# A change to a kernel

A Trainium2 kernel in Tile. Each change is traced through the code before it is run; then its result is given, and at the end why.

## The inputs

From the reference program:

~~~python
D_MODEL = 1024
BATCH = 1
SEQ = 256
DEPTH = 2
BLOCK = 128
EPS = 1e-6
NEG = -1e30
MLA_HEADS = 8
MLA_Q_RANK = 256
MLA_KV_RANK = 128
MLA_NOPE = 64
MLA_ROPE = 32
MLA_V = 64
MLA_WIDTH = MLA_HEADS * MLA_V
ROPE_THETA = 10000.0
SWA_HEADS = 8
SWA_KV_HEADS = 2
SWA_GROUP = SWA_HEADS // SWA_KV_HEADS
SWA_HEAD_DIM = 64
SWA_WINDOW = 128
SWA_WIDTH = SWA_HEADS * SWA_HEAD_DIM
SWA_KV_WIDTH = SWA_KV_HEADS * SWA_HEAD_DIM
DIFF_HEADS = 4
DIFF_HEAD_DIM = 64
DIFF_WIDTH = DIFF_HEADS * 2 * DIFF_HEAD_DIM
REL_BUCKETS = 32
REL_MAX_DIST = 128
REL_HEADS = SWA_HEADS + DIFF_HEADS
N_BRANCH = 3
IN_SPLITS = (MLA_Q_RANK, MLA_KV_RANK, MLA_ROPE, MLA_WIDTH,
             SWA_WIDTH, SWA_KV_WIDTH, SWA_KV_WIDTH, SWA_WIDTH,
             DIFF_WIDTH, DIFF_WIDTH, DIFF_WIDTH, DIFF_WIDTH,
             N_BRANCH * D_MODEL)
IN_COLS = sum(IN_SPLITS)
DEPTH_2 = 1
GRID_W = 64
CTX_LEN = 256
NA_HEAD_DIM = 64
N_NA_HEADS = (D_MODEL // 2) // NA_HEAD_DIM
NA_WIN_H = 8
NA_WIN_W = 16
def setup_inputs(seed=0):
    out = dict(first_inputs(seed))
    for name, value in second_inputs(seed + 1).items():
        if name != "x":
            out[name + "_2"] = value
    return out
def setup_inputs(seed=0):
    import zlib
    import numpy as np
    out = dict(_drawn_inputs(seed))
    spreads = {}
    factors = {'g_q': 2.696, 'sink': 8.0, 'g_post2_2': 4.34, 'na_rpb_2': 7.704}
    for name, (base, spread) in spreads.items():
        noise = np.random.default_rng([zlib.crc32(name.encode()), seed]).standard_normal(out[name].shape)
        drawn = base * np.exp(spread * noise) if base else spread * noise
        out[name] = jnp.asarray(drawn.astype(out[name].dtype))
    for name, factor in factors.items():
        out[name] = (out[name] * factor).astype(out[name].dtype)
    return out
~~~

## The kernel

This version passes the check below. Parts that the changes do not touch are left out, as marked.

~~~python
import math
from contextlib import ExitStack
import numpy as np
import concourse.bass as bass
import concourse.tile as tile
from concourse import mybir
from concourse._compat import with_exitstack
F32 = mybir.dt.float32
F32R = mybir.dt.float32r
U32 = mybir.dt.uint32
AF = mybir.ActivationFunctionType
ALU = mybir.AluOpType
AX = mybir.AxisListType
PSUM = bass.MemoryType.PSUM
P = 128
S = 256
D = 1024
KC = D // P
EPS = 1e-6
NEG = -1e30
HID = 2752
E = 16
CAP = 32
SL = 704
RAW = 1024
NRAW = 5
NSPL = 3
POOL_EVERY = 2
NL = 5
NW2 = 5
NW3 = 4
STAGE = None
def _fm(w, c0, n):
    return w[:, c0:c0 + n].reshape(-1, P, n).transpose(1, 0, 2).reshape(P, -1)
def _tm(w, k0, k1, c0, n):
    return w[k0 * P:k1 * P, c0:c0 + n].reshape(k1 - k0, P, n).transpose(1, 0, 2).reshape(P, -1)
def _tiles1(l, w_ada, w_in, w_uq, w_ukv, w_o, w_out):
    out = []
    def add(key, n, fn):
        out.append(((l,) + key, n, fn))
# ... lines 41 to 45 left out
    def uq(k):
        w = w_uq[l]
        r = w.reshape(256, 8, 96)[:, :, 64:96].reshape(256, 8, 2, 16)[:, :, ::-1].reshape(256, 256)
        return np.concatenate([w, r], axis=1)[k * P:(k + 1) * P]
# ... lines 50 to 52 left out
    def fm(name, c0, nt, perm=False):
        for i in range(nt):
            if perm:
                def mk(i=i):
                    w = w_in[l][:, c0:c0 + 512].reshape(D, 2, 4, 64).transpose(0, 2, 1, 3).reshape(D, 512)
                    return _fm(w, i * P, P)
            else:
                def mk(i=i):
                    return _fm(w_in[l], c0 + i * P, P)
            add((name, i), 1024, mk)
    def tm(name, c0):
        for h in range(4):
            add((name, h), 1024, lambda h=h: _tm(w_in[l], 2 * h, 2 * h + 2, c0, 512))
    fm("za", 416, 4)
    fm("qb", 928, 4, True)
    fm("kvb", 1440, 2)
    fm("zb", 1696, 4)
# ... lines 70 to 82 left out
FM2 = (("qn", 0), ("kn", 512), ("qh", 1536), ("zf", 2048), ("zb", 2560))
TM2 = (("vn", 1024), ("ih", 3072), ("gh", 3584))
def _tiles2(w_mod, w_in, w_out, w_router):
    out = []
    def add(key, n, fn):
        out.append((("m",) + key, n, fn))
# ... lines 89 to 102 left out
def _all_tiles(a=None):
    g = (lambda n: a[n]) if a is not None else (lambda n: None)
    t = []
    for l in range(2):
        t += _tiles1(l, g("w_ada"), g("w_in"), g("w_uq"), g("w_ukv"),
                     (g("w_o_mla"), g("w_o_swa"), g("w_o_diff")), g("w_out"))
    one = (lambda n: a[n][0]) if a is not None else (lambda n: None)
    t += _tiles2(one("w_mod_2"), one("w_in_2"), one("w_out_2"), one("w_router_2"))
    return t
def _offsets():
    off, o = {}, 0
    for key, n, _ in _all_tiles():
        off[key] = (o, n)
        o += n * P
    return off, o
def _pack_weights(a):
    off, tot = _offsets()
    flat = np.empty(tot, np.float32)
    for key, n, fn in _all_tiles(a):
        o, _ = off[key]
        flat[o:o + n * P] = np.ascontiguousarray(fn()).reshape(-1)
    return flat
WD_MAIN = 10 * 4 * 512
WD_ROW = WD_MAIN + 1536
# ... lines 127 to 141 left out
COLS = (("c", 8), ("c2", 8), ("cctx", 8), ("b_ada", 48), ("g_pre", 16), ("g_post", 16), ("g_q", 4), ("g_kv", 2),
        ("g_sub", 2), ("b_mod", 48), ("g_pre1", 8), ("g_post1", 8), ("g_pre2", 8), ("g_post2", 8), ("hgn", 1),
        ("lb", 8))
def _col_offsets():
    off, o = {}, 0
    for n, w in COLS:
        off[n] = (o, o + w)
        o += w
    return off, o
def _pack_cols(a):
    src = dict(c=a["c"], c2=a["c_2"], cctx=a["c_ctx_2"], b_ada=a["b_ada"], g_pre=a["g_pre"], g_post=a["g_post"],
               g_q=a["g_q"], g_kv=a["g_kv"], g_sub=a["g_sub"], b_mod=a["b_mod_2"], g_pre1=a["g_pre1_2"],
               g_post1=a["g_post1_2"], g_pre2=a["g_pre2_2"], g_post2=a["g_post2_2"], hgn=a["hg_norm_2"],
               lb=a["hg_lb_logits_2"])
    return np.ascontiguousarray(np.concatenate([np.asarray(src[n]).reshape(-1, P).T for n, _ in COLS], axis=1))
def _pack_rows(a):
    return np.ascontiguousarray(np.concatenate([np.asarray(a[n]).reshape(-1) for n in
                                                ("sink", "lam_q1", "lam_k1", "lam_q2", "lam_k2")])[None, :])
def _t5_bucket(rel):
    bounds = (1, 2, 3, 4, 5, 6, 7, 8, 12, 16, 23, 32, 46, 64, 91)
    n = np.abs(rel)
    return np.where(rel > 0, 16, 0) + np.searchsorted(np.array(bounds), n, side="right")
CST = (("ident", 128), ("tokid", 2))
# ... lines 165 to 167 left out
CSTS = (CST, CST1, CST2, CST3)
def _cst_offsets(cst=CST):
    off, o = {}, 0
    for n, w in cst:
        off[n] = (o, o + w)
        o += w
    return off, o
# ... lines 175 to 201 left out
    same = (p[:, None] // 32) == (p[None, :] // 32)
# ... lines 203 to 218 left out
    def __init__(self, hi, lo):
        self.hi, self.lo = hi, lo
    def __getitem__(self, i):
        return Op(self.hi[i], self.lo[i])
    def r(self, pat, **kw):
        return Op(self.hi.rearrange(pat, **kw), self.lo.rearrange(pat, **kw))
# ... lines 225 to 230 left out
)
LAYOUT2 = (
    (("f0", 512), ("f1", 512), ("qh", 512), ("kk0", 512), ("kk0", 512)),
    (("sp0", 1024), ("sp1", 1024), ("kpT0", 512)),
    (("kk1", 512), ("kk1", 512), ("qd0", 512), ("qd0", 512), ("d1s0", 512)),
    (("qd1", 512), ("qd1", 512), ("d1s1", 512), ("kp0", 512), ("kp1", 512)),
    (("ihx", 1024), ("am0", 512), ("am1", 512), ("kpT1", 512)),
)
class Carve:
    def __init__(self, big, pool, layout):
        self.big, self.pool, self.places, self.turn = big, pool, {}, {}
        for c, row in enumerate(layout):
            o = 0
            for tag, n in row:
                self.places.setdefault(tag, []).append((c, o, n))
                o += n
            assert o <= HID
    def tile(self, shape, dt, name=None, tag=None, bufs=None):
        if tag not in self.places:
            return self.pool.tile(shape, dt, name=name, tag=tag, bufs=bufs)
        k = self.turn.get(tag, 0)
        self.turn[tag] = k + 1
        c, o, n = self.places[tag][k % len(self.places[tag])]
        size = math.prod(shape[1:])
        assert size <= n and shape[0] == P
        v = self.big[c][:, o:o + size]
        if dt != F32:
            v = v.bitcast(dt)
        if len(shape) == 2:
            return v
        d = "abcd"[:len(shape) - 1]
        return v.rearrange("p (%s) -> p %s" % (" ".join(d), " ".join(d)), **dict(zip(d, shape[1:])))
@with_exitstack
def tile_kernel(ctx, tc, x_d, ctx_d, wf_d, wg_d, wu_d, wd_d, cols_d, rows_d, relb_d, rpb_d, cst_d, cst1_d, cst2_d, cst3_d, out_d):
    nc = tc.nc
    OFF, _ = _offsets()
    CO, ncol = _col_offsets()
    KO = {}
    for g in CSTS:
        KO.update(_cst_offsets(g)[0])
    persist = ctx.enter_context(tc.tile_pool(name="persist", bufs=1))
    small = ctx.enter_context(tc.tile_pool(name="small", bufs=4))
    mw1 = ctx.enter_context(tc.tile_pool(name="mw1", bufs=NL))
    t1 = ctx.enter_context(ExitStack())
    right = t1.enter_context(ExitStack())
    wr = right.enter_context(tc.tile_pool(name="wr", bufs=NRAW, side="right"))
    ws = right.enter_context(tc.tile_pool(name="ws", bufs=NSPL, side="right"))
    mid = right.enter_context(tc.tile_pool(name="mid", bufs=1, side="right"))
    left = t1.enter_context(ExitStack())
    wA = left.enter_context(tc.tile_pool(name="wA", bufs=1))
    pmm = ctx.enter_context(tc.tile_pool(name="pmm", bufs=3, space=PSUM))
    psc = ctx.enter_context(tc.tile_pool(name="psc", bufs=3, space=PSUM))
    ptp = ctx.enter_context(tc.tile_pool(name="ptp", bufs=2, space=PSUM))
    cols = persist.tile([P, ncol], F32, name="cols")
    nc.sync.dma_start(cols, cols_d)
    X = persist.tile([P, 2, D], F32, name="X")
    cst = persist.tile([P, P + 2], F32, name="cst")
    nc.sync.dma_start(cst, cst_d)
    ident = cst[:, 0:P]
    big = [mw1.tile([P, HID], F32, name="big%d" % i, tag="mw") for i in range(NL)]
    w1 = Carve(big, wA, LAYOUT1)
    cst1 = w1.tile([P, 640], F32, name="cst1", tag="cst1")
    def K(t, n):
        return t[:, KO[n][0]:KO[n][1]]
    def col(n, a=0, b=None):
        o0, o1 = CO[n]
        return cols[:, o0 + a:(o1 if b is None else o0 + b)]
    mhalf = persist.tile([P, 16], F32, name="mhalf")
    nc.vector.memset(mhalf, -0.5)
    ones = persist.tile([P, 1], F32, name="ones")
    nc.vector.memset(ones, 1.0)
    cnt = {"n": 0}
    def uid(s):
        cnt["n"] += 1
        return "%s_%d" % (s, cnt["n"])
    def st(n, nm="s", dt=F32, p=P):
        return small.tile([p, n], dt, name=uid(nm), tag="%s%d" % (nm, n))
    def dump(src):
        nc.sync.dma_start(out_d.rearrange("o (t p) d -> p (o t) d", p=P), src)
    def mm(ps, a, b, start, stop):
        nc.tensor.matmul(ps, a.hi, b.hi, start=start, stop=False)
        nc.tensor.matmul(ps, a.hi, b.lo, start=False, stop=False)
        nc.tensor.matmul(ps, a.lo, b.hi, start=False, stop=stop)
    def f32mm(ps, a, b, start=True, stop=True):
        nc.tensor.matmul(ps, a, b, start=start, stop=stop)
    def rstd(ss, n, scale=1.0, nm="rs"):
        w = ss.shape[1]
        v = st(w, nm)
        nc.vector.tensor_scalar(v, ss, scale / n, EPS, ALU.mult, ALU.add)
        nc.gpsimd.tensor_tensor(v, v, mhalf[:ss.shape[0], :w], ALU.pow)
        return v
    def ps_of(pool, tag):
        def f():
            return pool.tile([P, 512], F32, name=uid(tag), tag=tag)
        return f
    ps_mm, ps_sc, ps_tp = ps_of(pmm, "mm"), ps_of(psc, "sc"), ps_of(ptp, "tp")
    def load_raw(key):
        o, n = OFF[key]
        t = wr.tile([P, RAW], F32, name=uid("w"), tag="w")
        nc.sync.dma_start(t[:, :n], bass.AP(wf_d.tensor, wf_d.offset + o, [[n, P], [1, n]]))
        return t[:, :n]
    def split_to(dst, src):
        nc.scalar.copy(dst.hi, src)
        nc.vector.tensor_tensor(dst.lo, src, dst.hi.bitcast(F32), ALU.subtract)
    later = []
    def step():
        if later:
            if next(later[0], None) is None:
                later.pop(0)
                step()
    def W(key):
        cnt["w"] = cnt.get("w", 0) + 1
        if cnt["w"] % 2:
            step()
        t = load_raw(key)
        n = t.shape[1]
        hi = ws.tile([P, RAW], F32R, name=uid("wh"), tag="wh")[:, :n]
        lo = ws.tile([P, RAW], F32R, name=uid("wl"), tag="wl")[:, :n]
        nc.scalar.copy(hi, t)
        eng = nc.gpsimd if POOL_EVERY and cnt["w"] % POOL_EVERY == 0 else nc.vector
        eng.tensor_tensor(lo, t, hi.bitcast(F32), ALU.subtract)
        return Op(hi, lo)
    def fm_alloc(pool, tag, n, bufs=2):
        out = []
        for i in range(n // 4):
            hi = pool.tile([P, 4, S], F32R, name=uid(tag), tag=tag + "h", bufs=bufs)
            lo = pool.tile([P, 4, S], F32R, name=uid(tag), tag=tag + "l", bufs=bufs)
            out += [Op(hi[:, j], lo[:, j]) for j in range(4)]
        return out
    def silu_cols(src, n):
        th = st(n, "sc")
        nc.scalar.activation(th, src, AF.Tanh, scale=0.5)
        nc.vector.tensor_scalar(th, th, 1.0, 0.5, ALU.add, ALU.mult)
        r = persist.tile([P, n], F32, name=uid("silc"))
        nc.vector.tensor_tensor(r, th, src, ALU.mult)
        return r
# ... lines 367 to 369 left out
    def mod_group(keys, jobs):
        accs = [w1.tile([P, D], F32, name=uid("macc"), tag="macc", bufs=2) for _ in jobs]
        for k, key in enumerate(keys):
            yield True
            w = load_raw(key)
            for (c, _, _), acc in zip(jobs, accs):
                if k == 0:
                    nc.vector.tensor_scalar(acc, w, c[:, 0:1], None, ALU.mult)
                else:
                    nc.vector.scalar_tensor_tensor(acc, w, c[:, k:k + 1], acc, ALU.mult, ALU.add)
        for (_, out, bias), acc in zip(jobs, accs):
            tp = ps_tp()
            for i in range(8):
                f32mm(tp[:, i:i + 1], acc[:, i * P:(i + 1) * P], ones)
            nc.vector.tensor_tensor(out, tp[:, 0:8], bias, ALU.add)
    def bcast_row(src, dst):
        for hf in range(2):
            tp = ps_tp()
            for i in range(4):
                f32mm(tp[:, i * P:(i + 1) * P], src[:, 4 * hf + i:4 * hf + i + 1].to_broadcast([P, P]), ident)
            nc.vector.tensor_copy(dst[:, hf * 512:(hf + 1) * 512], tp)
    modv = [persist.tile([P, 24], F32, name="mod%d" % l) for l in range(2)]
    m2 = persist.tile([P, 48], F32, name="m2")
    mc = persist.tile([P, 16], F32, name="mc")
    def mods1(l, q):
        return mod_group([(l, "ada", q, k) for k in range(8)],
                  [(cact, modv[l][:, 8 * q:8 * q + 8], col("b_ada", 24 * l + 8 * q, 24 * l + 8 * q + 8))])
    def mods2(q):
        jobs = [(cact2, m2[:, 8 * q:8 * q + 8], col("b_mod", 8 * q, 8 * q + 8))]
        if q < 2:
            jobs.append((cactc, mc[:, 8 * q:8 * q + 8], col("b_mod", 8 * q, 8 * q + 8)))
        return mod_group([("m", "mod", q, k) for k in range(8)], jobs)
    def normalise(src, xn):
        ss = st(2, "ss")
        nc.scalar.activation(xn[:, 0], src[:, 0], AF.Square, accum_out=ss[:, 0:1])
        nc.vector.tensor_tensor_reduce(xn[:, 1], src[:, 1], src[:, 1], 1.0, 0.0, ALU.mult, ALU.add, accum_out=ss[:, 1:2])
        r = rstd(ss, D)
        nc.vector.tensor_scalar(xn[:, 0], src[:, 0], r[:, 0:1], None, ALU.mult)
        nc.scalar.mul(xn[:, 1], src[:, 1], r[:, 1:2])
    def transposed(xn, a, b, dst, pool):
        for i in range(0, KC, 2):
            tp = ps_tp()
            for j in range(2):
                for t in range(2):
                    nc.tensor.transpose(tp[:, j * S + t * P:j * S + (t + 1) * P], xn[:, t, (i + j) * P:(i + j + 1) * P],
                                        ident)
            for j in range(2):
                k = i + j
                s = tp[:, j * S:(j + 1) * S]
                f = pool.tile([P, S], F32, name=uid("h32"), tag="h32", bufs=2)
                nc.scalar.activation(dst[k].hi, s, AF.Identity, bias=b[:, k:k + 1], scale=a[:, k:k + 1])
                nc.vector.tensor_scalar(f, s, a[:, k:k + 1], b[:, k:k + 1], ALU.mult, ALU.add)
                nc.vector.tensor_tensor(dst[k].lo, f, dst[k].hi.bitcast(F32), ALU.subtract)
    def fm_proj(keys, hT, emit):
        for i in range(0, len(keys), 2):
            o = ps_mm()
            for j in range(2):
                w = W(keys[i + j]).r("p (k c) -> p k c", k=KC)
                for k in range(KC):
                    mm(o[:, j * S:(j + 1) * S], w[:, k], hT[k], k == 0, k == KC - 1)
            emit(i // 2, o.rearrange("p (j s) -> p j s", j=2))
    def tm_proj(keys, n, hT, emit):
        o = [ps_mm(), ps_mm()]
        for h, key in enumerate(keys):
            w = W(key).r("p (k c) -> p k c", k=2)
            for t in range(2):
                for k in range(2):
                    kk = 2 * h + k
                    mm(o[t][:, :n], hT[kk][:, t * P:(t + 1) * P], w[:, k], kk == 0, kk == KC - 1)
        for t in range(2):
            emit(t, o[t][:, :n])
    def ks(name, n, pre):
        return [pre + (name, i) for i in range(n)]
    def silu2(dst, ps):
        nc.scalar.activation(dst, ps, AF.Tanh, scale=0.5)
        nc.vector.scalar_tensor_tensor(dst, dst, 1.0, ps, ALU.add, ALU.mult)
    def finish():
        while later:
            step()
    nc.sync.dma_start(X, x_d.rearrange("o (t p) d -> p (o t) d", p=P))
    xn0 = wA.tile([P, 2, D], F32, name="xn0", tag="xn")
# ... lines 451 to 454 left out
    trow = nc.dram_tensor("rel_rows", [12, 512], F32, kind="Internal").ap()
    def rel_rows():
        relb = w1.tile([P, 12], F32, name="relb", tag="relb")
        nc.vector.memset(relb[32:33, 0:8], NEG)
        nc.vector.memset(relb[32:33, 8:12], 0.0)
        nc.sync.dma_start(relb[0:32], relb_d)
        onehot = w1.tile([P, 512], F32, name="onehot", tag="og")
        nc.sync.dma_start(onehot, cst1_d[:, 640:1152])
        tps = ps_tp()
        f32mm(tps[:12], relb[:33], onehot[:33])
        tsb = w1.tile([P, 512], F32, name="tsb", tag="rp")
        nc.vector.tensor_copy(tsb[:12], tps[:12])
        nc.sync.dma_start(trow, tsb[:12])
    def rel_tile(h):
        t = w1.tile([P, 384], F32, name=uid("rel"), tag="rel", bufs=2)
        nc.sync.dma_start(t, bass.AP(trow.tensor, trow.offset + h * 512, [[1, P], [1, 384]]))
        return t
    sink = persist.tile([P, 16], F32, name="sink")
    lam = persist.tile([P, 2], F32, name="lam")
    lam_init = [0.8 - 0.6 * math.exp(-0.3 * l) for l in range(2)]
    def lambdas():
        nc.sync.dma_start(sink, rows_d[:, 0:16].to_broadcast([P, 16]))
        rows = w1.tile([P, 512], F32, name="rows", tag="og")
# ... lines 478 to 490 left out
    def back(a):
        d = [list(x) for x in a.ap]
        return bass.AP(a.tensor, a.offset + (d[-1][1] - 1) * d[-1][0], d[:-1] + [[-d[-1][0], d[-1][1]]])
    def tiles_back(a):
        return back(a.rearrange("p j (t q) -> p (j t) q", t=2))
    def softmax_rows(sc, bias, sinkcol, half):
        mx = st(2, "mx")
        if bias is not None:
            for t in range(2):
                nc.vector.tensor_tensor_reduce(sc[:, t], sc[:, t], bias[:, (1 - t) * P:(1 - t) * P + S], 1.0, -3e38,
                                               ALU.add, ALU.max, accum_out=mx[:, t:t + 1])
        else:
# ... lines 503 to 509 left out
        p = w1.tile([P, 2, S], F32, name=uid("p"), tag="p", bufs=3)
        for t in range(2):
            nc.scalar.activation(p[:, t], sc[:, t], AF.Exp, bias=nm[:, t:t + 1], accum_out=sm[:, t:t + 1])
        if sinkcol is not None:
            es = st(2, "es")
            nc.scalar.activation(es, nm, AF.Exp, bias=sinkcol)
            nc.vector.tensor_tensor(sm, sm, es, ALU.add)
        r = st(2, "r")
# ... lines 518 to 521 left out
    def transpose_p(p, rev):
        tp = ps_tp()
        for kt in range(2):
            for t in range(2):
                nc.tensor.transpose(tp[:, kt * S + t * P:kt * S + (t + 1) * P], p[:, t, kt * P:(kt + 1) * P], ident)
        PT = w1.tile([P, 2, S], F32, name=uid("PT"), tag="PT", bufs=2)
        dst = PT.rearrange("p k (t q) -> p (k t) q", t=2)
        nc.scalar.copy(back(dst) if rev else dst, tp.rearrange("p (x q) -> p x q", x=4))
        return PT
    def layer1(l, xn, after_tok, before_out):
        L = (l,)
        md = modv[l]
        A = st(8, "modA")
        nc.vector.scalar_tensor_tensor(A, md[:, 8:16], 1.0, col("g_pre", 8 * l, 8 * l + 8), ALU.add, ALU.mult)
        B = md[:, 0:8]
        if xn is None:
            xn = w1.tile([P, 2, D], F32, name=uid("xn"), tag="xn")
# ... lines 539 to 541 left out
        cqT = w1.tile([P, 2, S], F32, name=uid("cqT"), tag="cqT")
        ckvT = w1.tile([P, S], F32, name=uid("ckvT"), tag="ckvT")
        ps_kr = ps_sc()
        def on_tok(t, ps):
            ss = st(2, "ss")
            u = w1.tile([P, 416], F32, name=uid("tok"), tag="tok", bufs=2)
# ... lines 548 to 559 left out
            nc.scalar.mul(u[:, 256:384], ps[:, 256:384], r[:, 1:2])
            tp = ps_tp()
            for i in range(3):
                nc.tensor.transpose(tp[:, i * P:(i + 1) * P], u[:, i * P:(i + 1) * P], ident)
# ... lines 564 to 570 left out
        def gate_fm(name):
            z = w1.tile([P, 4, S], F32, name=uid("z"), tag="z", bufs=2)
            def on(i, ps):
                silu2(z[:, 2 * i:2 * i + 2], ps)
            fm_proj(ks(name, 4, L), hT, on)
            return z
        za = gate_fm("za")
        qm = w1.tile([P, 8, S], F32, name=uid("qm"), tag="qm")[:96]
        km = w1.tile([P, 8, S], F32, name=uid("km"), tag="km")[:96]
        vm = w1.tile([P, 2, 512], F32, name=uid("vm"), tag="v", bufs=2)
# ... lines 581 to 586 left out
        for g in range(4):
# ... lines 588 to 597 left out
            tmp = w1.tile([P, 2, S], F32, name=uid("rp"), tag="rp")[:96]
# ... lines 599 to 613 left out
        def attend(pair, qk, bias, sinkcols, v_of, z, oT):
# ... lines 615 to 629 left out
            f = w1.tile([P, S], F32, name=uid("o32"), tag="o32", bufs=2)
# ... lines 631 to 636 left out
        y = w1.tile([P, KC, S], F32, name=uid("y"), tag="qm")
        def gate_cols(b, i):
            g = w1.tile([P, 2, S], F32, name=uid("g"), tag="g", bufs=4)
            def on(_, ps):
                nc.scalar.activation(g, ps, AF.Tanh, scale=0.5)
            fm_proj([L + ("g%d" % b, 2 * i + j) for j in range(2)], hT, on)
            return g
# ... lines 644 to 660 left out
        qb = w1.tile([P, 4, S], F32, name=uid("qb"), tag="q", bufs=2)
        kb = w1.tile([P, S], F32, name=uid("kb"), tag="kb")
        vb = w1.tile([P, 2, P], F32, name=uid("vb"), tag="vb")
        def on_qb(i, ps):
            nc.scalar.mul(tiles_back(qb[:, 2 * i:2 * i + 2]), ps.rearrange("p j (t q) -> p (j t) q", t=2), 0.125)
        fm_proj(ks("qb", 4, L), hT, on_qb)
        def on_kvb(i, ps):
            nc.scalar.copy(kb, ps[:, 0])
            u = w1.tile([P, S], F32, name=uid("vbT"), tag="vbT")
            nc.vector.tensor_copy(u, ps[:, 1])
            tp = ps_tp()
            for t in range(2):
                nc.tensor.transpose(tp[:, t * P:(t + 1) * P], u[:, t * P:(t + 1) * P], ident)
            nc.vector.tensor_copy(vb, tp[:, 0:S].rearrange("p (t c) -> p t c", t=2))
# ... lines 675 to 679 left out
            def qk(j, pr=pr):
                h = 2 * pr + j
                g = h // 4
                return qb[64 * g:64 * g + 64, h % 4], kb[64 * g:64 * g + 64]
# ... lines 684 to 687 left out
        qc = w1.tile([P, 4, S], F32, name=uid("qc"), tag="q", bufs=2)
        kz = w1.tile([P, 2, 4 * S], F32, name=uid("kz"), tag="km")
        kc = kz[:, 0].rearrange("p (k s) -> p k s", k=4)
        def on_qc(i, ps):
            nc.scalar.mul(tiles_back(qc[:, 2 * i:2 * i + 2]), ps.rearrange("p j (t q) -> p (j t) q", t=2), 0.125)
        fm_proj(ks("qc", 4, L), hT, on_qc)
        def on_kc(i, ps):
            nc.vector.tensor_copy(kc[:, 2 * i:2 * i + 2], ps)
        fm_proj(ks("kc", 4, L), hT, on_kc)
        vc = w1.tile([P, 2, 512], F32, name=uid("vc"), tag="v", bufs=2)
        def on_vc(t, ps):
            nc.vector.tensor_copy(vc[:, t], ps)
        tm_proj(ks("vc", 4, L), 512, hT, on_vc)
        zc = kz[:, 1].rearrange("p (t c) -> p t c", t=2)
        def on_zc(t, ps):
            silu2(zc[:, t], ps)
# ... lines 704 to 707 left out
        ocs = w1.tile([P, 2, 512], F32, name=uid("ocs"), tag="z", bufs=2)
        for h in range(4):
            bias = rel_tile(8 + h)
            scs = [ps_sc().rearrange("p (t s) -> p t s", t=2) for _ in range(2)]
            for t in range(2):
                for j in range(2):
                    f32mm(scs[j][:, t], qc[64 * j:64 * j + 64, h, t * P:(t + 1) * P], kc[64 * j:64 * j + 64, h])
            (p0, r0), (p1, r1) = [softmax_rows(scs[j], bias, None, False) for j in range(2)]
            nc.vector.tensor_scalar(r1, r1, lam[:, l:l + 1], None, ALU.mult)
            for t in range(2):
                nc.vector.tensor_scalar(p0[:, t], p0[:, t], r0[:, t:t + 1], None, ALU.mult)
                nc.vector.scalar_tensor_tensor(p0[:, t], p1[:, t], r1[:, t:t + 1], p0[:, t], ALU.mult, ALU.add)
            at = transpose_p(p0, True)
            po = ps_tp()
            for t in range(2):
                for kt in range(2):
# ... lines 724 to 726 left out
        for t in range(2):
            heads_out(ocs[:, t], zc[:, t], gsub, oTc, t, w1.tile([P, 512], F32, name=uid("og"), tag="og"))
# ... lines 729 to 732 left out
        gpb = w1.tile([P, D], F32, name=uid("gpb"), tag="gpb")
# ... lines 734 to 739 left out
    def heads_out(o, z, gcol, oT, t, og):
# ... lines 741 to 744 left out
        for h in range(4):
            nc.vector.scalar_tensor_tensor(og[:, h * P:(h + 1) * P], o[:, h * P:(h + 1) * P], r[:, h:h + 1],
                                           z[:, h * P:(h + 1) * P], ALU.mult, ALU.mult)
        tp = ps_tp()
        for h in range(4):
            nc.tensor.transpose(tp[:, h * P:(h + 1) * P], og[:, h * P:(h + 1) * P], ident)
# ... lines 751 to 755 left out
    def token_out(keys, aT, scl, gpb, pool, tag):
        ys = pool.tile([P, 2, D], F32, name=uid("ys"), tag=tag)
        ss = st(4, "ss")
        for n in range(2):
            def on(t, ps, n=n):
                nc.scalar.activation(ys[:, t, n * 512:(n + 1) * 512], ps, AF.Square, scale=scl,
                                     accum_out=ss[:, 2 * t + n:2 * t + n + 1])
                nc.vector.tensor_tensor(ys[:, t, n * 512:(n + 1) * 512], ps, gpb[:, n * 512:(n + 1) * 512], ALU.mult)
# ... lines 764 to 772 left out
    knc = mid.tile([P, 4, S], F32, name="knc")
    vnc = mid.tile([P, 2, 512], F32, name="vnc")
    S0 = [mid.tile([P, 4, P], F32, name="S0_%d" % d) for d in range(2)]
    zeros = mid.tile([P, S], F32, name="zeros")
    lbv = persist.tile([P, 4], F32, name="lbv")
    omlb = persist.tile([P, 4], F32, name="omlb")
    A1 = persist.tile([P, 8], F32, name="A1")
    Ac = persist.tile([P, 8], F32, name="Ac")
    A2 = persist.tile([P, 8], F32, name="A2")
# ... lines 782 to 795 left out
    def forget(keys, i, hT, kk, f):
        def on(_, o):
            nc.scalar.activation(f, o, AF.Sigmoid)
            nc.scalar.activation(kk, o, AF.Sigmoid, scale=-1.0)
            for j in range(2):
                h = 2 * i + j
                nc.vector.tensor_scalar(f[:, j], f[:, j], omlb[:, h:h + 1], lbv[:, h:h + 1], ALU.mult, ALU.add)
                nc.gpsimd.tensor_scalar(kk[:, j], kk[:, j], omlb[:, h:h + 1], None, ALU.mult)
        fm_proj(keys, hT, on)
    def scan(out, f, rev):
        return (back(out), back(f)) if rev else (out, f)
    C = ("m",)
    def ctx_norm(pool, xtag, jtag, jb, ttag, tpool):
        cx = pool.tile([P, 2, D], F32, name=uid("cx"), tag=xtag)
        nc.sync.dma_start(cx, ctx_d.rearrange("o (t p) d -> p (o t) d", p=P))
        cj = pool.tile([P, D], F32, name=uid("cj"), tag=jtag, bufs=jb)
# ... lines 812 to 821 left out
    def ctx_first():
        nc.vector.scalar_tensor_tensor(Ac, mc[:, 8:16], 1.0, col("g_pre1"), ALU.add, ALU.mult)
        hc["T"] = ctx_norm(w1, "km", "macc", 2, "oT", w1)
    def ctx_keys():
        hcT = hc["T"]
        def on_knc(i, ps):
            nc.scalar.copy(knc[:, 2 * i:2 * i + 2], ps)
        fm_proj(ks("kn", 4, C), hcT, on_knc)
        def on_vnc(t, ps):
            nc.scalar.copy(vnc[:, t], ps)
        tm_proj(ks("vn", 4, C), 512, hcT, on_vnc)
    def ctx_values(hcT):
        ihc = wA.tile([P, 2, 512], F32, name="ihc", tag="q", bufs=2)
        def on_ihc(t, ps):
            nc.scalar.copy(ihc[:, t], ps)
        tm_proj(ks("ih", 4, C), 512, hcT, on_ihc)
        return ihc
    def ctx_gates(hcT, d, i):
        fk = wA.tile([P, 2, 2, S], F32, name=uid("fk"), tag="z", bufs=2)
        gk = wA.tile([P, 2, 2, S], F32, name=uid("gk"), tag="v", bufs=2)
        f, kk, g = fk[:, 0], fk[:, 1], gk[:, 0]
        forget([C + ("zb" if d else "zf", 2 * i + j) for j in range(2)], i, hcT, kk, f)
        for j in range(2):
            if d == 0:
                nc.vector.memset(g[:, j, S - 1:S], 1.0)
                o, q = scan(g[:, j, 0:S - 1], f[:, j, 1:S], True)
            else:
                nc.vector.memset(g[:, j, 0:1], 1.0)
                o, q = scan(g[:, j, 1:S], f[:, j, 0:S - 1], False)
            nc.vector.tensor_tensor_scan(o, q, zeros[:, 0:S - 1], 1.0, ALU.mult, ALU.add)
        nc.gpsimd.tensor_tensor(kk, kk, g, ALU.mult)
        return kk, gk[:, 1]
    def ctx_state(ihc, d, i, G):
        kk, kt = G
        tp = ps_tp()
        for j in range(2):
            for t in range(2):
                nc.tensor.transpose(tp[:, j * S + t * P:j * S + (t + 1) * P], kk[:, j, t * P:(t + 1) * P], ident)
        nc.vector.tensor_copy(kt, tp.rearrange("p (j s) -> p j s", j=2))
        so = ps_tp()
        for j in range(2):
            h = 2 * i + j
            for t in range(2):
                f32mm(so[:, j * P:(j + 1) * P], kt[:, j, t * P:(t + 1) * P], ihc[:, t, h * P:(h + 1) * P], t == 0, t == 1)
        nc.vector.tensor_copy(S0[d][:, 2 * i:2 * i + 2], so[:, 0:2 * P].rearrange("p (h v) -> p h v", h=2))
    def biases():
        rel_rows()
        lambdas()
# ... lines 870 to 880 left out
    G1 = persist.tile([P, 8], F32, name="G1")
    G2 = persist.tile([P, 8], F32, name="G2")
    nc.vector.scalar_tensor_tensor(A1, m2[:, 8:16], 1.0, col("g_pre1"), ALU.add, ALU.mult)
    nc.vector.scalar_tensor_tensor(A2, m2[:, 32:40], 1.0, col("g_pre2"), ALU.add, ALU.mult)
    nc.vector.tensor_tensor(G1, m2[:, 16:24], col("g_post1"), ALU.mult)
    nc.vector.tensor_tensor(G2, m2[:, 40:48], col("g_post2"), ALU.mult)
    ba = Carve(big, wA, LAYOUT2)
    ihx = ba.tile([P, 2, 4, P], F32, tag="ihx")
    amat = [ba.tile([P, 2, S], F32, tag="am%d" % d) for d in range(2)]
    d1s = [ba.tile([P, 2, S], F32, tag="d1s%d" % d) for d in range(2)]
    def hg_tiles():
        return [[ba.tile([P, 2, S], F32, tag="%s%d" % (n, d)) for n in ("f", "kk", "qd", "kp")] for d in range(2)]
    def ch(a):
        return a.rearrange("p h (n c) -> p (h n) c", c=32)
    def hg_gates(i, T):
        qh = ba.tile([P, 2, S], F32, tag="qh")
        def on_qh(_, ps):
            nc.scalar.copy(qh, ps)
        fm_proj([C + ("qh", 2 * i + j) for j in range(2)], hT, on_qh)
        res = []
        for d, nm in enumerate(("zf", "zb")):
# ... lines 902 to 905 left out
            fe = ch(f)[:, :, edge:edge + 1]
            nc.gpsimd.tensor_copy(ch(d1s[d])[:, :, edge:edge + 1], fe)
            nc.gpsimd.memset(fe, 0.0)
            for j in range(2):
                o, q = scan(f[:, j], f[:, j], d == 1)
                _, q1 = scan(f[:, j], d1s[d][:, j], d == 1)
                nc.vector.tensor_tensor_scan(o, q, q1, 0.0, ALU.mult, ALU.add)
            ebe = st(16, "ebe")
            nc.vector.tensor_copy(ebe.unsqueeze(2), ch(f)[:, :, fin:fin + 1])
            nc.gpsimd.tensor_tensor(qd, qh, f, ALU.mult)
            for j in range(2):
                nc.vector.reciprocal(kp[:, j], f[:, j])
            nc.vector.tensor_tensor(kk, kk, kp, ALU.mult)
            nc.gpsimd.tensor_tensor(ch(kp), ch(kk), ebe.unsqueeze(2).to_broadcast([P, 16, 32]), ALU.mult)
            res.append((kk, qd, kp, ebe))
        return res
    def hg_within(R):
        kpTs = []
        for d in range(2):
            kk, qd, kp, _ = R[d]
            pa = ps_sc()
            for j in range(2):
                for t in range(2):
                    f32mm(pa[:, j * S + t * P:j * S + (t + 1) * P], kk[:, j, t * P:(t + 1) * P], qd[:, j, t * P:(t + 1) * P])
            nc.vector.copy_predicated(amat[d].rearrange("p h (t c) -> p (h t) c", t=2),
                                      masks[d].unsqueeze(1).to_broadcast([P, 4, P]), pa.rearrange("p (x c) -> p x c", x=4))
            kpT = ba.tile([P, 2, 2, P], F32, tag="kpT%d" % d)
            tp = ps_tp()
            for j in range(2):
                for t in range(2):
                    nc.tensor.transpose(tp[:, j * S + t * P:j * S + (t + 1) * P], kp[:, j, t * P:(t + 1) * P], ident)
            nc.scalar.copy(kpT, tp.rearrange("p (j t c) -> p j t c", j=2, t=2))
            kpTs.append(kpT)
        return kpTs
    def hg_states(h, R, kpTs):
        j = h % 2
        for c in range(4):
            nc.gpsimd.tensor_copy(ihx[32 * c:32 * c + 32, :, c, :], ih[32 * c:32 * c + 32, :, h * P:(h + 1) * P])
        sps = spx if j else [ba.tile([P, 8, P], F32, tag="sp%d" % d) for d in range(2)]
        for d in range(2):
            ebe, sp = R[d][3], sps[d]
            order = list(range(8)) if d == 0 else list(range(7, -1, -1))
            nc.scalar.copy(sp[:, order[0]], S0[d][:, h])
            for t in ((0, 1) if d == 0 else (1, 0)):
                pk = ps_sc()
                f32mm(pk, kpTs[d][:, j, t], ihx[:, t].rearrange("p c v -> p (c v)"))
                for n in order:
                    if n // 4 != t or n == order[7]:
                        continue
                    nx = order[order.index(n) + 1]
                    nc.vector.scalar_tensor_tensor(sp[:, nx], sp[:, n], ebe[:, 8 * j + n:8 * j + n + 1],
                                                   pk[:, (n % 4) * P:(n % 4 + 1) * P], ALU.mult, ALU.add)
        return sps
    def hg_out(h, R, sps):
        j = h % 2
        po = ps_tp()
        for t in range(2):
            ov = po[:, t * P:(t + 1) * P]
            for d in range(2):
                nc.tensor.matmul(ov, amat[d][:, j, t * P:(t + 1) * P], ih[:, t, h * P:(h + 1) * P], start=d == 0,
                                 stop=False, skip_group_check=True)
            for d in range(2):
                for c in range(4):
                    nc.tensor.matmul(ov[32 * c:32 * c + 32], R[d][1][:, j, t * P + 32 * c:t * P + 32 * c + 32],
                                     sps[d][:, 4 * t + c], start=False, stop=d == 1, skip_group_check=True)
        nc.scalar.copy(oh[:, :, h * P:(h + 1) * P], po[:, 0:S].rearrange("p (t c) -> p t c", t=2))
    lower_bounds()
    hcT = ctx_norm(wA, "km", "q", 2, "oT", wA)
    ihc = ctx_values(hcT)
    units = [(d, i) for d in range(2) for i in range(2)]
    G = []
    for n, u in enumerate(units):
        G.append(ctx_gates(hcT, *u))
        if n:
            ctx_state(ihc, *units[n - 1], G[n - 1])
    for v in d1s + amat + [ihx]:
        nc.gpsimd.memset(v, 0.0)
    xn = wA.tile([P, 2, D], F32, name="xn2", tag="xn")
    normalise(X, xn)
    hT = fm_alloc(wA, "hT", KC)
    transposed(xn, A1, B1, hT, wA)
    ohgh = wA.tile([P, 2, 2, 512], F32, name="ohgh", tag="km")
    oh, gh = ohgh[:, 0], ohgh[:, 1]
    def rotate(dst, src):
        pr = ps_mm()
        f32mm(pr, K(cst2, "rot"), src.rearrange("p j s -> p (j s)"))
        pr = pr.rearrange("p (j s) -> p j s", j=2)
        cs = K(cst2, "acos").unsqueeze(1).to_broadcast([P, 2, S])
        sn = K(cst2, "asin").unsqueeze(1).to_broadcast([P, 2, S])
        tmp = wA.tile([P, 2, S], F32, name=uid("rt"), tag="gpb")
        nc.vector.tensor_tensor(tmp, pr, sn, ALU.mult)
        nc.gpsimd.tensor_tensor(src, src, cs, ALU.mult)
        nc.gpsimd.tensor_tensor(dst, src.rearrange("p j (t q) -> p (j t) q", t=2),
                                tmp.rearrange("p j (t q) -> p (j t) q", t=2), ALU.add)
    def on_kn(i, ps):
        u = wA.tile([P, 2, S], F32, name=uid("ku"), tag="PT", bufs=2)
        nc.scalar.copy(u, ps)
        rotate(kr[:, 2 * i:2 * i + 2].rearrange("p j (t q) -> p (j t) q", t=2), u)
    def on_qn(i, ps):
        u = wA.tile([P, 2, S], F32, name=uid("qu"), tag="PT", bufs=2)
        nc.vector.tensor_scalar(u, ps, 0.125, None, ALU.mult)
        nc.scalar.mul(tiles_back(qn[:, 2 * i:2 * i + 2]), ps.rearrange("p j (t q) -> p (j t) q", t=2), 0.125)
        rotate(tiles_back(qr[:, 2 * i:2 * i + 2]), u)
    def on_vn(t, ps):
        nc.scalar.copy(vn[:, t], ps)
    def on_gh(t, ps):
        nc.scalar.activation(gh[:, t], ps, AF.Tanh, scale=0.5)
        nc.gpsimd.tensor_scalar(gh[:, t], gh[:, t], 1.0, None, ALU.add)
    R0 = hg_gates(0, hg_tiles())
    ctx_state(ihc, *units[3], G[3])
    ih = wA.tile([P, 2, 512], F32, name="ih", tag="q", bufs=2)
    def on_ih(t, ps):
        nc.scalar.copy(ih[:, t], ps)
    tm_proj(ks("ih", 4, C), 512, hT, on_ih)
    cst2 = wA.tile([P, 960], F32, name="cst2", tag="v", bufs=2)
    nc.sync.dma_start(cst2, cst2_d)
# ... lines 1022 to 1024 left out
    spxx = wA.tile([P, 2, 8, P], F32, name="spx", tag="xn")
    spx = [spxx[:, d] for d in range(2)]
    kr = wA.tile([P, 4, S], F32, name="kr", tag="v", bufs=2)
# ... lines 1028 to 1031 left out
    qn = wA.tile([P, 4, S], F32, name="qn", tag="z", bufs=2)
    qr = wA.tile([P, 4, S], F32, name="qr", tag="z", bufs=2)
# ... lines 1034 to 1037 left out
    vn = wA.tile([P, 2, 512], F32, name="vn", tag="q", bufs=2)
# ... lines 1039 to 1046 left out
    og = wA.tile([P, 2, 512], F32, name="og2", tag="xn")
    for t in range(2):
        heads_out(oh[:, t], gh[:, t], hgn, mixT[4:8], t, og[:, t])
    gpb = wA.tile([P, D], F32, name="gpb2", tag="gpb")
    bcast_row(G1, gpb)
    oacc = {}
    def out_part(n, h, first=False, last=False):
        w = W(C + ("wout", n, h)).r("p (k c) -> p k c", k=2)
        if first:
            oacc[n, 0] = ps_mm()
            oacc[n, 1] = ps_sc() if n else ps_mm()
        for t in range(2):
            for k in range(2):
                mm(oacc[n, t], mixT[2 * h + k][:, t * P:(t + 1) * P], w[:, k], first and k == 0, last and k == 1)
    for n in range(0 if STAGE == "mix" else 2):
        out_part(n, 2, first=True)
        out_part(n, 3)
    def na_scores(pr, j, t, rp):
        lo = 64 * j
        p = wA.tile([P, 512], F32, name=uid("pn"), tag="PT", bufs=2)
        sc = ps_sc()
        f32mm(sc[:, 0:S], qr[lo:lo + 64, pr, t * P:(t + 1) * P], kr[lo:lo + 64, pr])
        f32mm(sc[:, S:2 * S], qn[lo:lo + 64, pr, t * P:(t + 1) * P], knc[lo:lo + 64, pr])
# ... lines 1070 to 1074 left out
        nc.vector.tensor_scalar(m1, mx[:, 0:1], mx[:, 1:2], -1.0, ALU.max, ALU.mult)
        nc.scalar.activation(p, sc, AF.Exp, bias=m1, accum_out=sm)
        r = st(1, "r")
        nc.vector.reciprocal(r, sm)
        nc.vector.tensor_scalar(p, p, r, None, ALU.mult)
        return p
    def na_back(p, t, PT):
        tp = ps_tp()
        for kt in range(4):
            nc.tensor.transpose(tp[:, kt * P:(kt + 1) * P], p[:, kt * P:(kt + 1) * P], ident)
        nc.scalar.copy(back(PT[:, :, t * P:(t + 1) * P]), tp.rearrange("p (x q) -> p x q", x=4))
    def na_values(pr, PTs):
        ps = ps_tp()
        for kt in range(4):
            for j in range(2):
                h = 2 * pr + j
                v = (vn if kt < 2 else vnc)[:, kt % 2, 64 * h:64 * h + 64]
                f32mm(ps[64 * j:64 * j + 64, 0:S], v, PTs[j][:, kt], kt == 0, kt == 3)
        split_to(mixT[pr], ps[:, 0:S])
    todo = []
    for pr in range(4):
        PTs = []
        rp = wA.tile([P, 2, 2, 4, 64], F32, name=uid("rpb"), tag="hTl", bufs=2)
        for j in range(2):
            for t in range(2):
                for r in range(2):
                    nc.sync.dma_start(rp[64 * r:64 * r + 64, j, t],
                                      bass.AP(rpb_d.tensor, rpb_d.offset + (2 * pr + j) * 465 + (6 - 2 * t + r) * 31 + 15 - 63,
                                              [[1, 64], [31, 4], [1, 64]]))
            nc.gpsimd.tensor_tensor(rp[:, j], rp[:, j],
                                    K(cst2, "namask").unsqueeze(1).unsqueeze(1).to_broadcast([P, 2, 4, 64]), ALU.add)
            PT = wA.tile([P, 4, S], F32, name=uid("PTn"), tag="hTh", bufs=2)
# ... lines 1107 to 1115 left out
    if STAGE == "mix":
        yy = wA.tile([P, 8, S], F32, name="yy", tag="xn")
# ... lines 1118 to 1123 left out
    ys = wA.tile([P, 2, 2, 512], F32, name="ys", tag="xn")
    XT = wA.tile([P, 2, KC, P], F32, name="XT", tag="km")
    r2 = []
    for t in range(2):
# ... lines 1128 to 1134 left out
        for n in range(2):
            xv = X[:, t, n * 512:(n + 1) * 512]
            nc.vector.scalar_tensor_tensor(xv, ys[:, t, n], r, xv, ALU.mult, ALU.add)
            tp = ps_tp()
            for k in range(4):
                nc.tensor.transpose(tp[:, k * P:(k + 1) * P], xv[:, k * P:(k + 1) * P], ident)
# ... lines 1141 to 1146 left out
    wrt = wA.tile([P, KC, E], F32, name="wrt", tag="h32", bufs=2)
    o, n = OFF[C + ("rt",)]
    nc.sync.dma_start(wrt, bass.AP(wf_d.tensor, wf_d.offset + o, [[n, P], [E, KC], [1, E]]))
    blkc = wA.tile([E, 512], F32, name="blkc", tag="v", bufs=2)
    nc.sync.dma_start(blkc, cst3_d[:E, KO["blk"][0]:KO["blk"][1]])
    wra = wA.tile([P, KC, E], F32, name="wra", tag="h32", bufs=2)
    nc.vector.tensor_tensor(wra, wrt, A2.unsqueeze(2).to_broadcast([P, KC, E]), ALU.mult)
    pb = ps_tp()
    for k in range(KC):
        f32mm(pb[:, 0:E], B2[:, k:k + 1].to_broadcast([P, P]), wrt[:, k], k == 0, k == KC - 1)
    rb = st(E, "rb")
    nc.vector.tensor_copy(rb, pb[:, 0:E])
    affT = wA.tile([E, S], F32, name="affT", tag="z", bufs=2)
# ... lines 1160 to 1167 left out
        nc.scalar.activation(af, af, AF.Exp, bias=mx, accum_out=sm)
        nc.vector.reciprocal(sm, sm)
        nc.vector.tensor_scalar(af, af, sm, None, ALU.mult)
        tp = ps_tp()
        nc.tensor.transpose(tp[:E, 0:P], af, ident)
        nc.vector.tensor_copy(affT[:, t * P:(t + 1) * P], tp[:E, 0:P])
    top = wA.tile([E, 4, CAP], F32, name="top", tag="z", bufs=2)
# ... lines 1175 to 1182 left out
    blk = wA.tile([E, E, CAP], F32, name="blkidx", tag="PT", bufs=2)
# ... lines 1184 to 1190 left out
    sel = persist.tile([P, 2, E], F32, name="sel")
    for i, src in enumerate((idxf, vals)):
        rep = wA.tile([E, 4, CAP], F32, name=uid("rep"), tag="q", bufs=2)
# ... lines 1194 to 1199 left out
    mw2 = ctx.enter_context(tc.tile_pool(name="mw2", bufs=NW2, side="right", reuse_waits="tile"))
    mw3 = ctx.enter_context(tc.tile_pool(name="mw3", bufs=NW3, reuse_waits="tile"))
    me = ctx.enter_context(tc.tile_pool(name="me", bufs=1, reuse_waits="tile"))
    iota = me.tile([P, S], F32, name="iota")
    nc.sync.dma_start(iota, cst3_d[:, KO["iota"][0]:KO["iota"][1]])
    oneh = me.tile([P, 2, E * CAP], F32, name="oneh")
    def gather(g):
# ... lines 1207 to 1210 left out
        xs = me.tile([P, KC, P], F32, name=uid("xsT"), tag="xsT", bufs=2)
# ... lines 1212 to 1224 left out
    acc = me.tile([P, 2, D], F32, name="acc")
    z64 = me.tile([P, 64], F32, name="z64")
    nc.vector.memset(z64, 0.0)
    ns = [0]
    def slot():
        i = ns[0]
        ns[0] += 1
        if i < NL:
            return big[i]
        i %= NL + NW2 + NW3
        p = mw1 if i < NL else mw2 if i < NL + NW2 else mw3
        return p.tile([P, HID], F32, name=uid("mw"), tag="mw")
    def bank(pool, tag):
        return pool.tile([P, 512], F32, name=uid(tag), tag=tag)
    xs = gather(0)
    gpb2 = me.tile([P, D], F32, name="gpb3")
    for e in range(E):
# ... lines 1242 to 1256 left out
        hid = me.tile([P, 2, 352], F32, name=uid("hid"), tag="hid")
# ... lines 1258 to 1267 left out
        hT = me.tile([P, 6, P], F32, name=uid("hidT"), tag="hidT")
# ... lines 1269 to 1295 left out
        yd = me.tile([P, 2, 512], F32, name=uid("yd"), tag="yd")
        nc.scalar.copy(yd[:, 0], pd[0])
        nc.vector.tensor_copy(yd[:, 1], pd[1])
        pt = me.tile([P, S], F32, name=uid("pt"), tag="pt", bufs=2)
# ... lines 1300 to 1309 left out
    fj = me.tile([P, 2, 512], F32, name="fj", tag="yd")
# ... lines 1311 to 1340 left out
def kernel(**inputs):
    import concourse.bacc as _bacc
    from concourse.bass_utils import run_bass_kernel_spmd as _run
    arrays = host_arrays({k: np.asarray(v) for k, v in inputs.items()})
    nc = _bacc.Bacc("TRN2", target_bir_lowering=False, num_devices=1)
    args = [nc.dram_tensor(n, a.shape, mybir.dt.from_np(a.dtype), kind="ExternalInput").ap() for n, a in arrays.items()]
    args.append(nc.dram_tensor("out_0_dram", (1, S, D), F32, kind="ExternalOutput").ap())
    with tile.TileContext(nc) as tc:
        tile_kernel(tc, *args)
    r = _run(nc, [arrays], core_ids=[0])
    return r.results[0]["out_0_dram"]
~~~

## The check

Each version is built for the chip and then run in the instruction-level simulator with its race detector on. The run must end, and the outputs must be finite and agree with the reference within bounds. A version can fail by a data race, a semaphore race, a deadlock, NaN or inf, wrong values, a read of memory that it has not written, or a refusal by the build. The simulator fills memory that was never written with NaN and refuses most reads of bytes that still belong to an earlier tile. Tile gives a tile its slot at its first write; tiles of one tag take their slots in the order in which the code first writes them, while other ready work may be reordered; a deadlock over slots is found when the kernel is built.

## Change 1, to the kernel above

~~~diff
--- before.py
+++ after.py
@@ -29,6 +29,9 @@
 NL = 5
 NW2 = 5
 NW3 = 4
+MODN = 2
+STEPN = 3
+STEPD = 4
 STAGE = None
 def _fm(w, c0, n):
     return w[:, c0:c0 + n].reshape(-1, P, n).transpose(1, 0, 2).reshape(P, -1)
@@ -234,7 +237,7 @@
     (("sp0", 1024), ("sp1", 1024), ("kpT0", 512)),
     (("kk1", 512), ("kk1", 512), ("qd0", 512), ("qd0", 512), ("d1s0", 512)),
     (("qd1", 512), ("qd1", 512), ("d1s1", 512), ("kp0", 512), ("kp1", 512)),
-    (("ihx", 1024), ("am0", 512), ("am1", 512), ("kpT1", 512)),
+    (("kp0", 512), ("kp1", 512), ("am0", 512), ("am1", 512), ("kpT1", 512)),
 )
 class Carve:
     def __init__(self, big, pool, layout):
@@ -340,7 +343,7 @@
                 step()
     def W(key):
         cnt["w"] = cnt.get("w", 0) + 1
-        if cnt["w"] % 2:
+        if cnt["w"] % STEPD < STEPN:
             step()
         t = load_raw(key)
         n = t.shape[1]
@@ -378,10 +381,13 @@
                 else:
                     nc.vector.scalar_tensor_tensor(acc, w, c[:, k:k + 1], acc, ALU.mult, ALU.add)
         for (_, out, bias), acc in zip(jobs, accs):
-            tp = ps_tp()
-            for i in range(8):
-                f32mm(tp[:, i:i + 1], acc[:, i * P:(i + 1) * P], ones)
-            nc.vector.tensor_tensor(out, tp[:, 0:8], bias, ALU.add)
+            for i in range(0, 8, MODN):
+                if MODN < 8:
+                    yield True
+                tp = ps_tp()
+                for j in range(i, i + MODN):
+                    f32mm(tp[:, j - i:j - i + 1], acc[:, j * P:(j + 1) * P], ones)
+                nc.vector.tensor_tensor(out[:, i:i + MODN], tp[:, 0:MODN], bias[:, i:i + MODN], ALU.add)
     def bcast_row(src, dst):
         for hf in range(2):
             tp = ps_tp()
@@ -885,7 +891,6 @@
     nc.vector.tensor_tensor(G1, m2[:, 16:24], col("g_post1"), ALU.mult)
     nc.vector.tensor_tensor(G2, m2[:, 40:48], col("g_post2"), ALU.mult)
     ba = Carve(big, wA, LAYOUT2)
-    ihx = ba.tile([P, 2, 4, P], F32, tag="ihx")
     amat = [ba.tile([P, 2, S], F32, tag="am%d" % d) for d in range(2)]
     d1s = [ba.tile([P, 2, S], F32, tag="d1s%d" % d) for d in range(2)]
     def hg_tiles():
@@ -939,22 +944,21 @@
         return kpTs
     def hg_states(h, R, kpTs):
         j = h % 2
-        for c in range(4):
-            nc.gpsimd.tensor_copy(ihx[32 * c:32 * c + 32, :, c, :], ih[32 * c:32 * c + 32, :, h * P:(h + 1) * P])
         sps = spx if j else [ba.tile([P, 8, P], F32, tag="sp%d" % d) for d in range(2)]
         for d in range(2):
             ebe, sp = R[d][3], sps[d]
             order = list(range(8)) if d == 0 else list(range(7, -1, -1))
             nc.scalar.copy(sp[:, order[0]], S0[d][:, h])
+            pk = [ps_sc(), ps_sc()]
             for t in ((0, 1) if d == 0 else (1, 0)):
-                pk = ps_sc()
-                f32mm(pk, kpTs[d][:, j, t], ihx[:, t].rearrange("p c v -> p (c v)"))
-                for n in order:
-                    if n // 4 != t or n == order[7]:
-                        continue
-                    nx = order[order.index(n) + 1]
-                    nc.vector.scalar_tensor_tensor(sp[:, nx], sp[:, n], ebe[:, 8 * j + n:8 * j + n + 1],
-                                                   pk[:, (n % 4) * P:(n % 4 + 1) * P], ALU.mult, ALU.add)
+                for c in range(4):
+                    q = 2 * t + c // 2
+                    f32mm(pk[c % 2][:, q * P:(q + 1) * P], kpTs[d][32 * c:32 * c + 32, j, t],
+                          ih[32 * c:32 * c + 32, t, h * P:(h + 1) * P])
+            for n, nx in zip(order, order[1:]):
+                q = n // 2
+                nc.vector.scalar_tensor_tensor(sp[:, nx], sp[:, n], ebe[:, 8 * j + n:8 * j + n + 1],
+                                               pk[n % 2][:, q * P:(q + 1) * P], ALU.mult, ALU.add)
         return sps
     def hg_out(h, R, sps):
         j = h % 2
@@ -978,7 +982,7 @@
         G.append(ctx_gates(hcT, *u))
         if n:
             ctx_state(ihc, *units[n - 1], G[n - 1])
-    for v in d1s + amat + [ihx]:
+    for v in d1s + amat:
         nc.gpsimd.memset(v, 0.0)
     xn = wA.tile([P, 2, D], F32, name="xn2", tag="xn")
     normalise(X, xn)
~~~

### Trace

1. Hunks in order.
- Constants: `MODN = 2`, `STEPN = 3`, `STEPD = 4`.
- `LAYOUT2` row 4: `("ihx", 1024)` becomes second places for `kp0` and `kp1` in `big[4]`, columns 0:512 and 512:1024.
- `W`: `step()` runs when `cnt["w"] % 4 < 3`.
- `mod_group` tail: four rounds, each a `yield`, one `ps_tp()` tile (tag "tp", 2 bufs), two matmuls and one add on 2 columns.
- The `ihx` carve is removed.
- `hg_states`: GpSimd copies removed; two "sc" tiles `pk[0]`, `pk[1]` (3 bufs); eight K=32 matmuls per direction; the recurrence reads `pk[n % 2]`.
- `ihx` leaves the memset list.

2. Layout. Row 4 sums to 5 × 512 = 2560 ≤ 2752, so the assert holds. The first `hg_tiles()` takes turn 0: `big[3]` 1536:2048 and 2048:2560. The second takes turn 1: `big[4]` 0:512 and 512:1024. These bytes are no longer zeroed. Is `kp` read before it is written? `nc.vector.reciprocal(kp[:, j], f[:, j])` for j = 0, 1 writes all 2 × 256 columns ahead of `tensor_tensor(kk, kk, kp, ...)`. That line closes it. `am0` still starts at column 1024. The views belong to the tile `big[4]`, whose accesses Tile tracks.

3. `W` stepping. Counts 1, 2, 4, 5, 6, 8 step, and 3, 7 do not: 3 steps per 4 calls, against 2 before. A group needed 8 yields and now needs 12. That is 16 `W` calls before and 12 / 0.75 = 16 now, so the pace per group is unchanged up to a shift in phase of a call or two. The lines that fill `later` and call `finish()` are left out, so whether a reader of `modv`, `m2` or `mc` depends on that phase cannot be settled. `step()` runs before `load_raw(key)`, so its own "w" tile is written and consumed first.

4. `mod_group` tail. For i = 0: `tp[:, 0:1]` from `acc[:, 0:128]`, `tp[:, 1:2]` from `acc[:, 128:256]`, then `out[:, 0:2]`. For i = 6: chunks 6 and 7 go to `out[:, 6:8]` with `bias[:, 6:8]`. All 8 columns are covered. Each matmul has `start=True, stop=True`; the second clears bits and leaves column 0's data. The `yield` stands before `tp = ps_tp()`, so no "tp" slot is held across a pause. The "macc" tiles stay live for 4 or 8 more steps. The next group writes its `accs` only after this generator is popped. `ctx_norm` also uses tag "macc"; its placement is left out.

5. `hg_states`, the arithmetic. The old matmul contracted 128 tokens against a block-diagonal `ihx`, so column block c held the sum over partitions 32c..32c+31. The new one contracts only those 32 partitions: lhsT [32, 128], rhs [32, 128], out [128, 128]. Chunk n = 4t + c is written to `pk[c % 2]`, block `2t + c // 2`. It is read from `pk[n % 2]`, block `n // 2`. For n = 0: pk0, block 0 on both sides. For n = 5 (t = 1, c = 1): pk1, block 2 on both sides. For n = 6 (t = 1, c = 2): pk0, block 3 on both sides. For n = 7: pk1, block 3. The mapping agrees. `zip(order, order[1:])` drops the last n, as the old `continue` did. All 512 columns of both tiles are written before they are read, and nothing accumulates.

6. Operand legality. Both SBUF operands start at partition 32c, and the output starts at partition 0. The Trainium skill, "TensorE: Matmul & The Clock Gate", says the row position follows the operands' start partition and may be 0, 32, 64 or 96. So c = 0..3 land in four distinct row tiles, (0,0), (32,0), (64,0) and (96,0), all legal. The VectorE op has one PSUM tensor input, `pk`, and SBUF operands at partition 0.

7. Slots. Each d takes two "sc" tiles of three. For d = 0 both are written, read by seven VectorE ops and released. For d = 1, `pk[0]` takes the third slot and `pk[1]` waits for a release whose readers depend only on matmuls already issued. Within the printed lines there is no cycle; the call sites of `hg_states` are left out.

8. Banks against row tiles. Each `ps_sc()` tile is [128, 512] fp32, 2 KiB per partition, which is one bank. TensorE order for d = 0:
- t0 c0: row 0 → pk0, columns 0:128
- t0 c1: row 32 → pk1, columns 0:128
- t0 c2: row 64 → pk0, columns 128:256
- t0 c3: row 96 → pk1, columns 128:256
- t1 c0: row 0 → pk0, columns 256:384, and so on to c3.

So `pk[0]` is written from row tiles 0 and 64, and `pk[1]` from row tiles 32 and 96, each on all four quadrants because M = 128.

9. Does anything keep c0 and c2 apart? They write disjoint columns and read inputs that are already complete, so no data dependency joins them. Tile gives two TensorE instructions queue order only. The matmul for c1 sits between them. The same skill page says matmuls in distinct row groups run concurrently, with starts about 4 ns apart, in program order for start and end. That order does not stop overlap: c2 can start about 8 ns after c0, while a 128-column matmul streams for over 50 ns. The Trainium skill, "PSUM — Partial Sum Buffer", says different row tiles may not access one bank at the same time, that software must synchronise them, and that such a pair raises the collision error. Alternating over two banks separates neighbours only; four row tiles share two banks. No printed line adds a wait. The pairs c0/c2 and c1/c3 are unordered writes into one bank and quadrant.

10. Comparison with printed code. `scs[j]` in `layer1` gives each of its two row tiles its own PSUM tile. Both matmuls of `na_scores` into `sc` use the same `lo`. In `hg_out` the 32-wide matmuls differ in column tile, with K = 128. None of these puts two row tiles back to back in one bank.

11. Removed block. The GpSimd copies ordered `ihx` after `ih`. The matmuls now read `ih` directly and depend on the `on_ih` copies through Tile's tracking, so no needed wait is lost.

12. Weighing. Layout, indices, slots and the `mod_group` tail close. The stepping phase rests on left-out lines, keeps its rate, and is only a possible fault. The bank conflict of step 9 is present on every schedule, at the first `hg_states` call. The builder might refuse it, or a detector might compare only adjacent matmuls, but the printed lines show an unordered pair. The forecast is a PSUM bank conflict reported as a data race.

Verdict before the run: it fails with a data race (chance of passing: 27 in 100).

### Result

The version failed with a data race.

~~~text
PsumBankConflict: PSUM bank conflict (core 0): PE WRITE(sc_1608_8377) and the earlier PE WRITE(sc_1608_8377) both use PSUM bank 5, partitions 0-31, and nothing orders them: the earlier instruction is PE instruction #4714 and engine PE is only synchronized with PE instructions through #4641. PSUM collision: two Tensor Engine matmuls from different row tiles (stationary operands at SBUF partitions 0 and 64, tiling mode 32x128) write the same PSUM bank quadrant (partitions 0-127 and 0-127) without ordering. The PE array runs different row tiles of one tiling mode concurrently; on trn2 this is NRT error 1004 (PSUM_COLLISION) at 4 or more fp32 columns per matmul and silently wrong sums at 1-2 columns.
Prior Instruction I-8379 :  PE Matmult out=[dt.float32@sc_1608_8377_set:[[512, 128], [1, 128]]] in=[dt.float32@ih_8053_set:[[1024, 32], [1, 128]], dt.float32@big1_91_set+2048:[[2752, 32], [1, 128]]] start_tensor_calc=True stop_tensor_calc=True tile_size=(32, 128) tile_position=(0, 0) 
Current Instruction I-8381 :  PE Matmult out=[dt.float32@sc_1608_8377_set+128:[[512, 128], [1, 128]]] in=[dt.float32@ih_8053_set+65536:[[1024, 32], [1, 128]], dt.float32@big1_91_set+178176:[[2752, 32], [1, 128]]] start_tensor_calc=True stop_tensor_calc=True tile_size=(32, 128) tile_position=(64, 0) 
~~~

## Trying a fix

Step 9 found this fault: sc_1608_8377 is `pk[0]` in bank 5, I-8379 is chunk 0 at tile_position (0, 0) and I-8381 chunk 2 at (64, 0). The index `c % 2` set it off; each of four row tiles needs its own PSUM tile.

~~~diff
--- before.py
+++ after.py
@@ -950,14 +950,14 @@
             order = list(range(8)) if d == 0 else list(range(7, -1, -1))
             nc.scalar.copy(sp[:, order[0]], S0[d][:, h])
-            pk = [ps_sc(), ps_sc()]
+            pk = [ps_sc(), ps_sc(), ps_mm(), ps_mm()]
             for t in ((0, 1) if d == 0 else (1, 0)):
                 for c in range(4):
-                    q = 2 * t + c // 2
-                    f32mm(pk[c % 2][:, q * P:(q + 1) * P], kpTs[d][32 * c:32 * c + 32, j, t],
-                          ih[32 * c:32 * c + 32, t, h * P:(h + 1) * P])
+                    if 4 * t + c != order[7]:
+                        f32mm(pk[c][:, t * P:(t + 1) * P], kpTs[d][32 * c:32 * c + 32, j, t],
+                              ih[32 * c:32 * c + 32, t, h * P:(h + 1) * P])
             for n, nx in zip(order, order[1:]):
-                q = n // 2
+                q = n // 4
                 nc.vector.scalar_tensor_tensor(sp[:, nx], sp[:, n], ebe[:, 8 * j + n:8 * j + n + 1],
-                                               pk[n % 2][:, q * P:(q + 1) * P], ALU.mult, ALU.add)
+                                               pk[n % 4][:, q * P:(q + 1) * P], ALU.mult, ALU.add)
         return sps
     def hg_out(h, R, sps):
~~~

Chunk n = 4t + c lands in `pk[c]`, block t, and is read from `pk[n % 4]`, block `n // 4`, so one bank sees one row tile. Every chunk written is now read, so VectorE separates a bank's successive owners. Each direction holds two of three "sc" and two of three "mm" slots. The new "mm" use precedes `oacc` in the code; a left-out call site or later wrong values remain the smaller risks. Chance of passing: 83 in 100.

The patched version passed the check.

The run confirms the patch on the simulator, not on a chip. It cures the fault and keeps the K=32 split; it gives up two "mm" slots per direction and the matmul for `order[7]`, which nothing read. "one bank sees one row tile" holds only for one tile's life: with three "sc" slots, a bank can pass from `pk[0]` to `pk[1]` of the next direction. "needs its own PSUM tile" is too strict, since a wait would also do. That `hg_states` runs before `oacc` rests on left-out call sites. Which hunks were harmless alone is not proven.

## Why change 1 failed

The rule is in the Trainium skill, "PSUM — Partial Sum Buffer": different row tiles may not write one PSUM bank at the same time, and software must synchronise them. Disjoint columns are no protection. Before the change, one K=128 matmul against the block-diagonal `ihx` was a single row tile, so queue order was enough. A chip would be harmed too: that page reports error 1004 from 4 fp32 columns upward, and these matmuls write 128.

The trace in hindsight. Step 9 decided it, on the bank table of step 8. Step 3 is false for the two-job groups, `mods2` with `q < 2`: their tail yields 2 × 4 times, so they need 16 yields, or about 21 `W` calls against 16 before, and "keeps its rate" in step 12 repeats the slip. The result settles the doubts of step 12: the build accepts the kernel, and the detector compares matmuls that are not adjacent. The pair c1/c3 is not reported, since the run stopped first; `pk[c]` removes it as well. Steps 3, 4 and 7 rested partly on left-out lines. The patched version keeps the stepping, the `mod_group` tail and the layout, so the check finds no fault in them together. Step 7's slot argument is borne out by the build, which finds a deadlock over slots and accepted the failing version; the patched version allocates differently and was accepted too.

To carry over. When a matmul is split along its partitions, so that the operands of its parts start at different partitions among 0, 32, 64 and 96, list the PSUM bank each row tile writes. Row tiles of one tiling mode that write the same PSUM bank quadrant need separate banks, a wait or an explicit drain; disjoint columns or alternation over two banks do not separate four row tiles.
